# A change to a kernel

A Trainium2 kernel in raw Bass. Each change is traced through the code before it is run; then its result is given, and at the end why.

## The inputs

From the reference program:

~~~python
D_MODEL = 1024
BATCH = 1
SEQ = 512
DEPTH = 2
HG_HEADS = 4
HG_DIM = 128
HG_WIDTH = HG_HEADS * HG_DIM
HG_CHUNK = 64
NSA_HEADS = 8
NSA_KV_HEADS = 2
NSA_GROUP = NSA_HEADS // NSA_KV_HEADS
NSA_DIM = 64
NSA_WIDTH = NSA_HEADS * NSA_DIM
NSA_KV_WIDTH = NSA_KV_HEADS * NSA_DIM
CMP_LEN = 32
CMP_STRIDE = 16
CMP_HIDDEN = 256
SLC_LEN = 64
SLC_TOP = 16
SLC_QBLOCK = 32
WINDOW = 512
SWA_QBLOCK = 128
N_BRANCH = 3
MIX_WIDTH = HG_WIDTH + NSA_WIDTH
D_FF = ((8 * D_MODEL + 3 * 256 - 1) // (3 * 256)) * 256
ROPE_THETA = 10000.0
RMS_EPS = 1e-6
NEG = -1e30
FORCED_SCORE = 1e9
IN_SPLITS = (HG_WIDTH, HG_WIDTH, HG_WIDTH, HG_WIDTH, NSA_WIDTH,
             NSA_KV_WIDTH, NSA_KV_WIDTH, NSA_KV_WIDTH, NSA_KV_WIDTH, NSA_KV_WIDTH, NSA_KV_WIDTH,
             NSA_HEADS * N_BRANCH)
IN_WIDTH = sum(IN_SPLITS)
IN_SPLIT_POINTS = tuple(int(v) for v in np.cumsum(IN_SPLITS)[:-1])
DEPTH_2 = 1
HEAD_DIM = 64
FOX_HEADS = 8
FOX_WIDTH = FOX_HEADS * HEAD_DIM
DIFF_HEADS = 4
def setup_inputs(seed=0):
    out = dict(first_inputs(seed))
    for name, value in second_inputs(seed + 1).items():
        if name != "x":
            out[name + "_2"] = value
    return out
def setup_inputs(seed=0):
    import zlib
    import numpy as np
    out = dict(_drawn_inputs(seed))
    spreads = {}
    factors = {'hg_lb_logits': 5.621,
     'q_gain': 4.261,
     'k_gain': 4.115,
     'cmp_pe_k': 3.168,
     'g_mix_2': 3.455,
     'b_fgate_2': 4.58,
     'lambda_q2_2': 3.255,
     'lambda_k2_2': 8.0,
     'g_diff_sub_2': 7.875,
     'g_cross_2': 8.0,
     'g_mem_2': 8.0,
     'g_ffn_2': 2.915,
     'b_group_2': 8.0,
     'b_expert_2': 8.0,
     'g_final_2': 2.757}
    for name, (base, spread) in spreads.items():
        noise = np.random.default_rng([zlib.crc32(name.encode()), seed]).standard_normal(out[name].shape)
        drawn = base * np.exp(spread * noise) if base else spread * noise
        out[name] = __import__('jax').numpy.asarray(drawn.astype(out[name].dtype))
    for name, factor in factors.items():
        out[name] = (out[name] * factor).astype(out[name].dtype)
    return out
~~~

## The kernel

This version passes the check below. Parts that the changes do not touch are left out, as marked.

~~~python
from contextlib import ExitStack
import numpy as np
import concourse.bass as bass
from concourse import mybir
F32 = mybir.dt.float32
F32R = mybir.dt.float32r
BF16 = mybir.dt.bfloat16
I32 = mybir.dt.int32
ALU = mybir.AluOpType
ACT = mybir.ActivationFunctionType
AX = mybir.AxisListType
P = 128
T = 512
D = 1024
KO = D // P
QT = T // P
DEPTH = 2
HEADS = 8
CMP_N = (T - 32) // 16 + 1
# ... lines 20 to 22 left out
MEM = 256
NEXP = 32
TB = 64
# ... lines 26 to 39 left out
NTILES = DEPTH * T_LAYER + B_TILES
C_MIX, C_FFN, C_GN, C_QG, C_KG, C_PE, C_LB, NCOL = 0, 8, 16, 17, 18, 21, 85, 93
# ... lines 42 to 49 stand in the diff
K_ONES, K_BEFORE, K_TID = (2 + QT) * P, (3 + QT) * P, (4 + QT) * P
K_GRAM = K_TID + 8
# ... lines 52 to 74 left out
def build(nc, ring_w, xT_in, cols_in, misc_in, tabs_in, masks_in, par_in, sel_in, pos_in, memT_in, gfin_in,
          w_gate, w_up, w_down, hm_dram, y_dram, out):
    ctx = ExitStack()
    with ctx:
        def sb(name, shape, dt=F32):
            return ctx.enter_context(nc.sbuf_tensor(name, shape, dt))
        PS = ctx.enter_context(nc.psum_tensor("PS", [P, 8, 512], F32))
        xT = sb("xT", [P, KO, T])
# ... lines 83 to 87 left out
        xn = xraw[:, 0:KO * T].rearrange("p (a b) -> p a b", b=T)
# ... lines 89 to 99 left out
        tabs = sb("tabs", [P, 2 * T])
# ... lines 101 to 104 left out
        sq2 = sb("sq2", [P, 2, T])
        lnb = sb("lnb", [P, T])
        cos, sin = tabs[:, 0:T], tabs[:, T:2 * T]
        ones_d, ones_h, ones_64, rotm, ident = (mats[:, i * P:i * P + P] for i in range(5))
# ... lines 109 to 155 left out
        weight = dict(G=(arena[:, 8192:12288], arena[:, 0:4096]), U=(arena[:, 12288:16384], arena[:, 4096:8192]),
                      D=(arena[:, 16384:20480], xraw[:, KO * T:]))
        yg = [at_(1024 * i, D) for i in range(2 * QT)]
        xtok = ring
        xflat = xT[:, :, :].rearrange("p a b -> p (a b)")
# ... lines 161 to 167 stand in the diff
        ftmp = sb("ftmp", [P, 2, T])
        ekb_r, = aliased(F32R, ("ekb_r", [P, 4, T]))
# ... lines 170 to 174 left out
        gtmp = sb("gtmp", [P, 8 * P])
# ... lines 176 to 180 left out
        rstd = rrs[:, 0, :]
# ... lines 182 to 188 left out
        DB = ekb[:, :, :].rearrange("p (v a) (g s) -> p v a g s", a=2, g=2)
# ... lines 190 to 193 left out
        Rc = sb("Rc", [P, 24])
# ... lines 195 to 198 left out
        sems = {k: ctx.enter_context(nc.semaphore(k)) for k in EV}
# ... lines 200 to 207 left out
        a_ch = ctx.enter_context(nc.semaphore("a_ch"))
        v_ch = ctx.enter_context(nc.semaphore("v_ch"))
        g_ch = ctx.enter_context(nc.semaphore("g_ch"))
        par = misc_all[:, :, :].rearrange("p a b -> p (a b)")
# ... lines 212 to 220 left out
        hmt = (ekb[:, 0:2, :].rearrange("p a b -> p (a b)"), ekb[:, 2:4, :].rearrange("p a b -> p (a b)"),
               qg[:, :, :].rearrange("p a b -> p (a b)"), qnb[:, :, :].rearrange("p a b -> p (a b)"))
        lg = tabs[:, 0:144].rearrange("p (q e) -> p q e", e=36)
        em, oh1, oh2, rnk, tmpe = (tabs[:, 144 + 128 * i:272 + 128 * i].rearrange("p (q e) -> p q e", e=NEXP)
                                   for i in range(5))
        rt = tabs[:, 784:1024]
        pos = sb("pos", [P, 2, QT])
        wts = sb("wts", [P, 2, QT])
        slot8 = sb("slot8", [P, 3, 2 * QT])
        idxi = sb("idxi", [P, 2], I32)
        idyi = sb("idyi", [P, 2], I32)
        hidf = hid[:, :, :, :].rearrange("p a b c -> p (a b c)")
        hid_i = hidf.bitcast(I32).unsqueeze(2)
        tabx, taby = hid_i[0:TB, 0:NBLK, :], hid_i[0:TB, NBLK:2 * NBLK, :]
        ovi = sb("ovi", [P, 24], I32)
        Ab = hidf[:, 2 * NBLK + TB:2 * NBLK + 2 * TB].bitcast(BF16).rearrange("p (q e) -> p q e", e=NEXP)
        sq2b = sq2[:, :, :].rearrange("p a b -> p (a b)").bitcast(BF16)
        rankoh = sq2b[:, 0:8 * TB].rearrange("p (j s) -> p j s", s=TB)
        blkoh = sq2b[:, 8 * TB:8 * TB + 24 * NBLK].rearrange("p (j c b) -> p j c b", c=3, b=NBLK)
# ... lines 240 to 245 stand in the diff
            "ff",
            "gm", "useD")}
        MS.update({k: [ctx.enter_context(nc.semaphore(f"m_{k}{u}")) for u in range(n)]
                   for k, n in (("xg", 2), ("wG", 4), ("wU", 4), ("wD", 4), ("wS", 2), ("yd", 2), ("yg", QT))})
        def lin(i, u, mult=1, c=0):
            v = i * (2 * mult) + (u * mult + c)
            return max(v, 0) if isinstance(v, int) else v
# ... lines 253 to 260 stand in the diff
                body(i, 1, True, True)
            body(end // 2 - 1, 0, True, True)
            body(end // 2 - 1, 1, True, False)
        def overflow(eng):
            return eng.If(eng.value_load(ovi[0:1, 16:17], min_val=0, max_val=OVER) > 0)
        def nth(name, l, n):
            return l * EV[name] + (n + CREDIT.get(name, 0))
        NSA_BANKS = (0, 1, 7)
        NSA_QT = 18
        def nsa_items():
            items = []
            for qt in range(QT):
# ... lines 273 to 275 left out
                for br in range(2):
# ... lines 277 to 285 left out
                    for g in range(2):
                        half = slice(64 * g, 64 * g + 64)
# ... lines 288 to 301 left out
        def block2_pairs():
            pairs, turn, scaled = [], 0, 0
            for qt in range(QT):
                qs, n = slice(qt * P, qt * P + P), P * (qt + 1)
                for j in range(8):
                    i, fox, its = j % 4, j >= 4, []
                    for c in range(2):
                        half = slice(64 * c, 64 * c + 64)
# ... lines 310 to 320 left out
        def cross_pairs(m0, turn, scaled):
            pairs = []
            for m in range(8):
                qt, i = m // 2, m % 2
                its = []
                for c in range(2):
                    half = slice(64 * c, 64 * c + 64)
# ... lines 328 to 362 left out
        def _(sp):
# ... lines 364 to 382 left out
            sp.wait_ge(sems["xs"], nth("xs", DEPTH, 8))
            def load(w, i, u, e, h, free=False):
                if not free:
                    sp.wait_ge(MS["useD" if w == "D" else "gm"], lin(i, u, 2, h - 3))
                half = slice(2048 * h, 2048 * h + 2048)
                src = {"G": w_gate, "U": w_up, "D": w_down}[w][e]
                sp.dma_start(weight[w][u % 2][:, half], src[:, half]).then_inc(MS["w" + w][2 * (u % 2) + h], 16)
# ... lines 390 to 396 left out
            def load_first_down(h):
                sp.dma_start(first_down[h], w_down[0][:, 2048 * h:2048 * h + 2048]).then_inc(MS["wS"][h], 16)
            load_gu(0, 0, 0, True)
# ... lines 400 to 406 stand in the diff
            load_first_down(1)
            load_gu(1, 0, 2)
            load_gu(1, 1, 3)
            with sp.Fori(2, NEXP // 2) as i:
# ... lines 411 to 414 left out
            sp.wait_ge(MS["ro"], 1)
# ... lines 416 to 435 left out
        def _(pool):
# ... lines 437 to 509 left out
            def scatter(i, u, last=False):
                if last:
                    pool.wait_ge(MS["yd"][u % 2], dma_of(i, u - 2))
                else:
                    pool.wait_ge(MS["yea"], lin(i, u, 1, 1))
                    pool.wait_ge(MS["yev"], lin(i, u, 1, 1))
                pool.sem_inc(MS["go"], 1)
                nc.gpsimd.tensor_copy(idyi[0:TB, u % 2:u % 2 + 1], taby[:, i * 2 + u, :]).then_inc(MS["gy"], 1)
                pool.wait_ge(MS["gy"], lin(i, u, 1, 1))
                if last:
                    pool.wait_ge(MS["yea"], lin(i, u, 1, 1))
                    pool.wait_ge(MS["yev"], lin(i, u, 1, 1))
# ... lines 522 to 525 left out
            pool.wait_ge(MS["hd"], 16 * QT)
            pool.wait_ge(MS["ti"], 1)
            first_gather(0)
            first_gather(1)
            def moe_g(i, u, prev, next_):
# ... lines 531 to 536 stand in the diff
            pool.wait_ge(MS["yd"][1], dma_of(NEXP // 2 - 1, 1))
            with overflow(pool):
                blocks(pool, moe_g, NEXP, NEXP + OVB)
# ... lines 540 to 543 left out
        def _(act_e):
# ... lines 545 to 548 left out
            tables = {"set": None}
# ... lines 550 to 561 left out
                nc.scalar.activation(rstd[:, 0:w], lnb[:, 0:w], ACT.Exp, scale=-0.5).then_inc(sems["rstd"], 1)
# ... lines 563 to 576 left out
                nc.scalar.activation(rstd[:, :], lnb[:, :], ACT.Exp, scale=-0.5).then_inc(sems["rstd"], 1)
# ... lines 578 to 593 left out
            def evac(l, t):
                act_e.wait_ge(sems["tile"], nth("tile", l, tile_of(t) + 1))
                src = PS[:, t % 2, :]
# ... lines 597 to 786 left out
            def attend_nsa(l):
                ln_exp_tables()
                for s in range(len(NSA) + NSA_V + 1):
# ... lines 790 to 794 left out
                            act_e.wait_ge(sems["tr"], nth("tr", l, k - 7))
# ... lines 796 to 808 left out
                    if it and it["kind"] == "full":
                        k, n = it["k"], it["n"]
                        act_e.wait_ge(sems["rc"], nth("rc", l, it["f"] // 2 + 1))
                        nc.scalar.activation(Pr8[k % 8][:, 0:n], Pr8[k % 8][:, 0:n], ACT.Identity,
                                             scale=Rc[:, it["f"] % 8:it["f"] % 8 + 1]).then_inc(sems["ps"], 1)
# ... lines 814 to 824 left out
                        act_e.wait_ge(sems["tr"], nth("tr", l, TURN_OF[pr["m"] - 3]))
                    nc.scalar.activation(Pr[k % 6][:, 0:n], PS[:, bank_of(k), 0:n], ACT.Exp, bias=nmx[:, k % 4, 0:1],
                                         accum_out=Lt[:, 0, k % 8:k % 8 + 1]).then_inc(sems["p"], 1)
            def scale_rows(l, pr, Pr):
                act_e.wait_ge(sems["rc"], nth("rc", l, pr["m"] + 1))
                for it in pr["its"][:len(pr["turns"])]:
                    k, n = it["k"], pr["n"]
                    nc.scalar.activation(Pr[k % 6][:, 0:n], Pr[k % 6][:, 0:n], ACT.Identity,
                                         scale=Rc[:, k % 8:k % 8 + 1]).then_inc(sems["ps"], 1)
# ... lines 834 to 884 left out
            def attend_cross(l):
                ln_exp_tables()
                for m in range(len(CROSS) + B2_V):
# ... lines 888 to 893 left out
                    if m >= 4 and m % 2 == 0:
                        qt = m // 2 - 2
                        act_e.wait_ge(sems["pv"], nth("pv", l, len(BL2) + 2 * qt + 2))
                        nc.scalar.activation(xs[:, :, 0, qt * P:qt * P + P], by_chunk(PS[:, 5 + qt % 2, 0:2 * P]),
                                             ACT.Identity).then_inc(sems["yh"], 1)
# ... lines 899 to 910 left out
            tables["set"] = None
            ln_exp_tables()
            act_e.wait_ge(sems["b_in"], 48)
            for kind, i in STEPS2:
# ... lines 915 to 942 stand in the diff
                nc.scalar.activation(sil, PS[0:TB, 2, :], ACT.Silu).then_inc(MS["sl"], 1)
            def y_a(i, u, bank=5):
                act_e.wait_ge(MS["useD"], lin(i, u, 2, 2))
                act_e.wait_ge(MS["yd"][(u - 2) % 2], dma_of(i, u - 2))
# ... lines 947 to 956 stand in the diff
                blocks(act_e, moe_a, NEXP, NEXP + OVB)
                y_a((NEXP + OVB) // 2 - 1, 1, 2)
            tables["set"] = None
# ... lines 960 to 971 left out
        def _(v):
            ch = {"base": 0, "n": 0}
            def v_step():
                ch["n"] += 1
                return ch["base"] + ch["n"]
# ... lines 977 to 980 left out
                                            ).then_inc(sems["xn"], 1)
# ... lines 982 to 988 left out
            def step(l, kind, i):
# ... lines 990 to 999 left out
                    v.wait_ge(sems["rstd"], nth("rstd", l, i + 1))
# ... lines 1001 to 1068 left out
                elif kind == "rr":
# ... lines 1070 to 1075 left out
                    src = PS[:, 7, 0:n] if i < 6 else PS[:, 5, 384:384 + n]
# ... lines 1077 to 1081 left out
                elif kind == "dbuild":
                    v.wait_ge(sems["evac"], nth("evac", l, 19 + i))
                    for part in range(2):
                        for g in range(2):
                            for hf in range(2):
                                src = craw[64 * g:64 * g + 64, i, :].rearrange("p (s j two) -> p s j two", j=8, two=2)
                                pc = C_PE + 32 * i + 16 * hf + 8 * part
                                pe = lcol[64 * g:64 * g + 64, pc:pc + 8].unsqueeze(1).broadcast_to([64, 32, 8])
                                dst = DB[64 * hf:64 * hf + 64, i, part, g, :].rearrange("p (s j) -> p s j", j=8)
                                ins = nc.vector.tensor_tensor(dst, src[:, :, :, hf], pe, ALU.add)
                    ins.then_inc(sems["dbuild"], 1)
                elif kind == "cmpo":
                    v.wait_ge(sems["vc"], nth("vc", l, 1))
                    for j in range(4):
                        rows = slice(32 * j, 32 * j + CMP_N)
# ... lines 1097 to 1144 left out
                elif kind == "ffn":
                    def hidden_pair(j):
                        v.wait_ge(sems["rstd"], nth("rstd", l, 2))
# ... lines 1148 to 1174 left out
                                                    ).then_inc(sems["xs"], 1)
                    nc.vector.tensor_copy(lcol[:, :], cols[:, 1, :]).then_inc(sems["params"], 1)
# ... lines 1177 to 1183 stand in the diff
                        g = (M_MIX, M_MEM, M_CROSS, M_FFN)[i] + c
                        buf, src, w = (xr, xT, T) if i in (0, 2) else (memn, memn, MEM) if i == 1 else (xn, xT, T)
                        nc.vector.scalar_tensor_tensor(out=buf[:, c, :], in0=src[:, c, :], scalar=par[:, g:g + 1],
                                                       in1=rstd[:, 0:w], op0=ALU.mult, op1=ALU.mult
                                                       ).then_inc(sems["xr" if i in (0, 2) else "xn"], 1)
                    if i in (0, 2):
                        low_parts(l, i // 2)
                elif kind == "angles":
                    ang, kf = gtmp[:, 0:T], gtmp[:, T:2 * T]
                    nc.vector.tensor_copy(kf, ang.bitcast(I32)).then_inc(v_ch, 1)
                    v.wait_ge(v_ch, v_step())
                    nc.vector.tensor_scalar(ang, kf, par[:, M_FREQ:M_FREQ + 1], None, ALU.mult).then_inc(v_ch, 1)
# ... lines 1196 to 1253 left out
                elif kind == "rr":
# ... lines 1255 to 1257 left out
                    dst = dq[:, i, :] if i < 4 else dk[:, i - 4, :]
# ... lines 1259 to 1309 left out
                                                   ).then_inc(sems["xn"], 1)
# ... lines 1311 to 1335 left out
                nc.vector.tensor_tensor(fac, fac, gates[:, it["qt"], :].rearrange("p (h b) -> p b h", b=3)[:, 0, 4 * g:4 * g + 4],
                                        ALU.mult).then_inc(v_ch, 1)
# ... lines 1338 to 1351 left out
                                v.wait_ge(sems["tr"], nth("tr", l, k - 7))
# ... lines 1353 to 1381 left out
                        nc.vector.tensor_tensor(Rc[:, f:f + 2], Rc[:, f:f + 2], gates[:, it["qt"], g:g + 13:12],
                                                ALU.mult).then_inc(sems["rc"], 1)
# ... lines 1384 to 1389 left out
                        v.wait_ge(sems["tr"], nth("tr", l, k + 1))
# ... lines 1391 to 1409 left out
                    nc.vector.reciprocal(Rc[:, c:c + 2], Lt[:, 0, c:c + 2]).then_inc(sems["rc"], 1)
# ... lines 1411 to 1414 left out
                                            ).then_inc(sems["rc"], 1)
            def turned(l, pr, PT):
                for t in pr["turns"]:
                    n = pr["n"]
                    v.wait_ge(sems["tr"], nth("tr", l, t + 1))
# ... lines 1420 to 1516 left out
            ch["n"] = 0
# ... lines 1518 to 1523 stand in the diff
            E_ = par[:, M_E:M_E + NEXP]
            def over(x, shape):
                return (x.unsqueeze(2) if x.shape[1] == shape[0] and shape[0] != shape[1] else x.unsqueeze(1)
                        ).broadcast_to([P, *shape])
# ... lines 1528 to 1540 stand in the diff
            ge = rt[:, 0:16].rearrange("p (q g) -> p q g", g=4)
            tt(ge, g4, gm.unsqueeze(2).broadcast_to([P, 4, 4]), ALU.subtract).then_inc(MS["rq"], 1)
            goh = tmpe[:, 0, 0:16].rearrange("p (q g) -> p q g", g=4)
            pri = tmpe[:, 0, 16:32].rearrange("p (q g) -> p q g", g=4)
            ts(desc, E_, -1.0, 32.0, ALU.mult, ALU.add).then_inc(v_ch, 1)
            v.wait_ge(v_ch, v_step())
            tt(pri, g4, gm.unsqueeze(2).broadcast_to([P, 4, 4]), ALU.is_equal).then_inc(v_ch, 1)
            v.wait_ge(v_ch, v_step())
            tt(pri, pri, desc[:, 0:4].unsqueeze(1).broadcast_to([P, 4, 4]), ALU.mult).then_inc(v_ch, 1)
            v.wait_ge(v_ch, v_step())
            red(prm, pri, AX.X, ALU.max).then_inc(v_ch, 1)
            v.wait_ge(v_ch, v_step())
            tt(goh, pri, prm.unsqueeze(2).broadcast_to([P, 4, 4]), ALU.is_equal).then_inc(v_ch, 1)
            v.wait_ge(v_ch, v_step())
            ts(goh, goh, -1.0, 1e30, ALU.add, ALU.mult).then_inc(v_ch, 1)
# ... lines 1556 to 1565 left out
            def first_best(vmax, oh):
                red(vmax, em[:, :, :], AX.X, ALU.max).then_inc(v_ch, 1)
                v.wait_ge(v_ch, v_step())
                tt(tmpe[:, :, :], em[:, :, :], bc(vmax), ALU.is_equal).then_inc(v_ch, 1)
                v.wait_ge(v_ch, v_step())
                tt(tmpe[:, :, :], tmpe[:, :, :], row(desc), ALU.mult).then_inc(v_ch, 1)
                v.wait_ge(v_ch, v_step())
                red(prm, tmpe[:, :, :], AX.X, ALU.max).then_inc(v_ch, 1)
                v.wait_ge(v_ch, v_step())
                tt(oh[:, :, :], tmpe[:, :, :], bc(prm), ALU.is_equal).then_inc(v_ch, 1)
                v.wait_ge(v_ch, v_step())
            first_best(v1, oh1)
            nc.vector.scalar_tensor_tensor(out=em[:, :, :], in0=oh1[:, :, :], scalar=-2e30, in1=em[:, :, :],
                                                 op0=ALU.mult, op1=ALU.add).then_inc(v_ch, 1)
            v.wait_ge(v_ch, v_step())
# ... lines 1581 to 1590 stand in the diff
            tt(more, ovc.unsqueeze(2).broadcast_to([P, NEXP, 7]), E_[:, 1:8].unsqueeze(1).broadcast_to([P, NEXP, 7]),
               ALU.is_ge).then_inc(v_ch, 1)
            v.wait_ge(v_ch, v_step())
            red(ovc, more, AX.X, ALU.add).then_inc(v_ch, 1)
            v.wait_ge(v_ch, v_step())
            nc.vector.memset(addr, 1.0).then_inc(v_ch, 1)
            v.wait_ge(v_ch, v_step())
            nc.vector.tensor_tensor_scan(incl, addr, ovc, 0.0, ALU.mult, ALU.add).then_inc(v_ch, 1)
            v.wait_ge(v_ch, v_step())
            tt(ovs, incl, ovc, ALU.subtract).then_inc(v_ch, 1)
            v.wait_ge(v_ch, v_step())
            tt(addr, ovs, E_, ALU.subtract).then_inc(v_ch, 1)
            v.wait_ge(v_ch, v_step())
            ts(addr, addr, float(NEXP - 1), float(TB), ALU.add, ALU.mult).then_inc(v_ch, 1)
            v.wait_ge(v_ch, v_step())
            ts(tmpe[:, :, :], ps_rank, float(TB) - 0.5, None, ALU.is_ge).then_inc(v_ch, 1)
            v.wait_ge(v_ch, v_step())
            tt(tmpe[:, :, :], tmpe[:, :, :], row(addr), ALU.mult).then_inc(v_ch, 1)
            v.wait_ge(v_ch, v_step())
            tt(rnk[:, :, :], tmpe[:, :, :], ps_rank, ALU.add).then_inc(v_ch, 1)
            v.wait_ge(v_ch, v_step())
            ts(addr, E_, float(TB), None, ALU.mult).then_inc(v_ch, 1)
            v.wait_ge(v_ch, v_step())
            tt(rnk[:, :, :], rnk[:, :, :], row(addr), ALU.add).then_inc(v_ch, 1)
            v.wait_ge(v_ch, v_step())
            for k, oh in enumerate((oh1, oh2)):
                tt(tmpe[:, :, :], rnk[:, :, :], oh[:, :, :], ALU.mult).then_inc(v_ch, 1)
                v.wait_ge(v_ch, v_step())
                red(pos[:, k, :], tmpe[:, :, :], AX.X, ALU.add).then_inc(v_ch, 1)
# ... lines 1620 to 1626 stand in the diff
               iota[:, 0:NBLK + 1].unsqueeze(1).broadcast_to([P, 8, NBLK + 1]), ALU.is_ge).then_inc(v_ch, 1)
            v.wait_ge(v_ch, v_step())
            red(blkno, reach[:, :, 1:], AX.X, ALU.add).then_inc(v_ch, 1)
# ... lines 1630 to 1633 left out
            tt(inblk[:, :, :], reach[:, :, 0:NBLK], reach[:, :, 1:], ALU.subtract).then_inc(v_ch, 1)
            v.wait_ge(v_ch, v_step())
            for j in range(8):
                ts(rankoh[:, j, :], iota[:, 0:TB], rank8[:, j:j + 1], None, ALU.is_equal)
            nc.vector.tensor_copy(blkoh[:, :, 0, :], inblk[:, :, :])
# ... lines 1639 to 1660 stand in the diff
            def er(x):
                return x.unsqueeze(1).broadcast_to([P, 16, NEXP])
            tt(j8, jj, er(ovs), ALU.is_ge).then_inc(v_ch, 1)
            v.wait_ge(v_ch, v_step())
            tt(j8b, jj, er(incl), ALU.is_lt).then_inc(v_ch, 1)
            v.wait_ge(v_ch, v_step())
            tt(j8, j8, j8b, ALU.mult).then_inc(v_ch, 1)
            v.wait_ge(v_ch, v_step())
            tt(j8, j8, er(E_), ALU.mult).then_inc(v_ch, 1)
            v.wait_ge(v_ch, v_step())
            red(small[:, 0:16], j8, AX.X, ALU.add).then_inc(v_ch, 1)
            v.wait_ge(v_ch, v_step())
# ... lines 1673 to 1691 stand in the diff
                tt(hid_tok, sil, PS[TB:P, 3, :], ALU.mult).then_inc(MS["hm"], 1)
            def hidden_turned(i, u):
                v.wait_ge(MS["th"], lin(i, u, 1, 1))
# ... lines 1695 to 1700 stand in the diff
                nc.vector.tensor_copy(ysb[u % 2][0:TB, T:D], PS[TB:2 * TB, bank, :]).then_inc(MS["yev"], 1)
            def moe_v(i, u, prev, next_):
# ... lines 1703 to 1713 stand in the diff
                y_v((NEXP + OVB) // 2 - 1, 1, 3)
            def scaled(qt):
# ... lines 1716 to 1722 stand in the diff
                y1, y2 = yg[2 * qt], yg[2 * qt + 1]
                nc.vector.scalar_tensor_tensor(out=y1, in0=y1, scalar=wts[:, 0, qt:qt + 1], in1=xtok[:, qt, :],
# ... lines 1725 to 1732 left out
        def _(pe):
# ... lines 1734 to 1751 left out
                    pe.wait_ge(sems["xn"], nth("xn", l, (wait if wait_low is None else wait_low) + c + 1))
                    ins = mm(out, whi[:, t % 2, c * P:c * P + P], xl[:, c, :], start=False, stop=(c == 7))
                return ins
            def step(l, kind, i):
# ... lines 1756 to 1797 left out
                elif kind == "rs":
# ... lines 1799 to 1804 left out
                    dst = PS[:, 6, 0:n] if i < 6 else PS[:, 5, 256:256 + n]
                    mm(dst, ones_64, sq2[:, i % 2, 0:n], start=True, stop=True).then_inc(sems["stat"], 1)
                elif kind == "rr":
# ... lines 1808 to 1810 left out
                    dst = PS[:, 7, 0:n] if i < 6 else PS[:, 5, 384:384 + n]
# ... lines 1812 to 1939 left out
            def step2(kind, i):
                l = DEPTH
                if kind == "norm":
                    if i == 1:
                        pe.wait_ge(sems["act_once"], ONCE["fls"])
                        pe.wait_ge(sems["sq"], nth("sq", l, 16))
# ... lines 1946 to 1952 stand in the diff
                    pe.wait_ge(sems["split"], nth("split", l, t + 1))
                    pe.wait_ge(sems["evac"], nth("evac", l, i - 1))
# ... lines 1955 to 1961 left out
                elif kind == "tok":
                    t0, nt, _, sem = TOK2[i]
# ... lines 1964 to 2011 left out
            def mean_square(l, n, j):
                pe.wait_ge(sems["sqadd"], nth("sqadd", l, j))
                mm(PS[:, 0, :], ones_d, sqe[:, 0, :], start=True, stop=False)
                for c in (6, 7):
                    pe.wait_ge(sems["sq"], nth("sq", l, 8 * n + c + 1))
                    ins = mm(PS[:, 0, :], ones_d, sqe[:, c, :], start=False, stop=(c == 7))
                ins.then_inc(sems["sqsum"], 1)
# ... lines 2019 to 2087 left out
                ins.then_inc(sems["tr"], 1)
# ... lines 2089 to 2144 left out
                    ins.then_inc(sems["tr"], 1)
# ... lines 2146 to 2161 left out
                pe.wait_ge(sems["xn"], nth("xn", l, 16))
# ... lines 2163 to 2198 left out
                            pe.wait_ge(sems[freed], nth(freed, l, pr["qt"]))
# ... lines 2200 to 2249 left out
                    step(l, kind, i)
            pe.wait_ge(sems["b_in"], 48)
# ... lines 2252 to 2269 stand in the diff
                for qt in range(QT):
                    for q in range(qt):
                        mm(PS[:, 1, 32 * qt:32 * qt + 32], ones_b, Ab[:, q, :], start=(q == 0), stop=False)
                    mm(PS[:, 1, 32 * qt:32 * qt + 32], before_b, Ab[:, qt, :], start=(qt == 0), stop=True)
# ... lines 2274 to 2296 stand in the diff
                for c in range(KO):
                    ins = nc.tensor.transpose(PS[:, c // 4, (c % 4) * P:(c % 4) * P + P],
                                              xg[u % 2][:, c * P:c * P + P], ident)
                ins.then_inc(MS["xt"], 1)
            def gate_up(i, u):
                pe.wait_ge(MS["xea"], lin(i, u, 1, 1))
                pe.wait_ge(MS["hm"], lin(i, u, 1, 0))
                for h in range(2):
# ... lines 2305 to 2311 left out
                    ins.then_inc(MS["gm"], 1)
# ... lines 2313 to 2319 left out
            def down(i, u, quarters=range(4), bank=5):
# ... lines 2321 to 2324 left out
                first = isinstance(i, int) and i == u == 0
# ... lines 2326 to 2337 left out
            def moe_p(i, u, prev, next_):
# ... lines 2339 to 2344 left out
                elif prev:
                    down(i, u - 1, range(2))
                    turn_h(i, u)
# ... lines 2348 to 2354 stand in the diff
                blocks(pe, moe_p, NEXP, NEXP + OVB)
def tile_of(t):
# ... lines 2357 to 2424 left out
def block2_tiles(a, out):
    w = a["w_in_2"][0]
    base = DEPTH * T_LAYER
    fq, fk, fv, _, dq, dk, dv, ga, gb = (w[:, o:o + n] for o, n in (
# ... lines 2429 to 2444 left out
def block2_params(a):
# ... lines 2446 to 2455 left out
    wge = np.concatenate([a["w_group_2"][0], a["w_expert_2"][0]], 1)
    out[:, M_WGE:M_WGE + 288] = lhs_tile(wge).reshape(P, 288)
    out[:, M_BGE:M_BGE + 36] = np.concatenate([a["b_group_2"][0], a["b_expert_2"][0]])
    out[:, M_IOTA:M_IOTA + P] = np.arange(P)
# ... lines 2460 to 2465 stand in the diff
    for l in range(DEPTH):
        out[:, l, C_MIX:C_MIX + 8] = a["norm_mix"][l].reshape(8, P).T
# ... lines 2468 to 2487 left out
def constants():
    half = 32
# ... lines 2490 to 2503 left out
    gm = []
# ... lines 2505 to 2508 left out
    tabs = np.concatenate([np.cos(ang), np.sin(ang)] + mats, 1).astype(np.float32)
    tok = np.arange(T).reshape(QT, P)
    masks = [np.eye(P), np.where(t > s, NEG, 0.0)]
    for qt in range(QT):
# ... lines 2513 to 2522 left out
def kernel(**inputs):
# ... lines 2524 to 2527 left out
    tabs, masks = constants()
# ... lines 2529 to 2552 left out
~~~

## The check

Each version is built for the chip and then run in the instruction-level simulator with its race detector on. The run must end, and the outputs must be finite and agree with the reference within bounds. A version can fail by a data race, a semaphore race, a deadlock, NaN or inf, wrong values, a read of memory that it has not written, or a refusal by the build. The simulator fills memory that was never written with NaN and refuses most reads of bytes that still belong to an earlier tile. The race detector takes semaphore waits and drains, with what follows from them, as order. Queue order serves between TensorE's matmuls and transposes, except in the row-tile case below; on another engine it does not order a compute instruction's write after an earlier compute instruction's read, whatever the distance. It also counts as data races, when nothing orders them, two engines on one PSUM bank and 32-partition quadrant, reads included; two matmuls from different row tiles of one tiling mode into one bank and quadrant; and two Pool instructions in which different Q7 cores both read or both write the same 16 partitions, the cores being counted from each operand's start partition. A wait on an engine's compute instruction covers its earlier compute instructions. Most reads of SBUF or PSUM bytes last written under another tensor's name are refused, padding included.

## Change 1, to the kernel above

~~~diff
--- before.py
+++ after.py
@@ -42,8 +42,8 @@
 ARENA = 20480
 LEVELS = 7
 MISC = 8 * 24 + 2 * 2 * 64
-M_MIX, M_MEM, M_CROSS, M_FFN, M_SUB, M_FREQ, M_BF, M_WF, M_LAM, M_WGE, M_BGE, M_IOTA, M_E, M_P, M_Q, M_END = (
-    0, 8, 16, 24, 32, 33, 34, 35, 99, 355, 643, 679, 807, 839, 840, 848)
+M_MIX, M_MEM, M_CROSS, M_FFN, M_SUB, M_FREQ, M_BF, M_WF, M_LAM, M_WGE, M_BGE, M_IOTA, M_E, M_P, M_Q, M_ROW, M_END = (
+    0, 8, 16, 24, 32, 33, 34, 35, 99, 355, 643, 679, 807, 839, 840, 848, 864)
 OVB = OVER + 1
 NBLK = NEXP + OVB + 2
 EMPTY = 8192.0
@@ -161,7 +161,7 @@
         xg = (xflat[:, 0:D], xflat[:, D:2 * D])
         ysb = (xflat[:, 2 * D:3 * D], xflat[:, 3 * D:4 * D])
         xgT = [xn[:, u, :].rearrange("p (a b) -> p a b", b=TB) for u in range(2)]
-        turned = PS[:, 0:2, :].rearrange("p c (a b) -> p (c a) b", b=P)
+        turned_x = PS[:, 0:2, :].rearrange("p c (a b) -> p (c a) b", b=P)
         sil, hid_tok = xn[TB:P, 2, :], xn[TB:P, 3, :]
         hT = [xn[:, 4, 4 * TB * u:4 * TB * u + 4 * TB].rearrange("p (a b) -> p a b", b=TB) for u in range(2)]
         memn = sb("memn", [P, KO, MEM])
@@ -240,6 +240,14 @@
         reach = ftmp[:, 0, 0:8 * (NBLK + 1)].rearrange("p (j b) -> p j b", b=NBLK + 1)
         inblk = ftmp[:, 1, 0:8 * NBLK].rearrange("p (j b) -> p j b", b=NBLK)
         hsilu = ftmp[:, 0, :]
+        oh12 = tabs[:, 272:528].rearrange("p (j e) -> p j e", e=NEXP)
+        gtmpb = gtmp[:, :].bitcast(BF16)
+        tok_at, row_at = (gtmpb[:, 512 * j:512 * j + 512].rearrange("p (j c e) -> p j c e", c=2, e=NEXP) for j in range(2))
+        ranks = gtmp[:, 512:768].rearrange("p (j e) -> p j e", e=NEXP)
+        counted = ftmp[:, 1, 0:160]
+        tables = hidf[:, 0:2 * NBLK].bitcast(I32).rearrange("p (c b) -> p c b", b=NBLK)[0:TB, :, 0:NEXP]
+        rtok = Rc[:, 0:QT]
+        gain8 = par[:, M_FFN:M_FFN + KO]
         MS = {k: ctx.enter_context(nc.semaphore("m_" + k)) for k in (
             "go", "gx", "gy", "lgT", "lgs", "lgv", "tr", "te", "hd", "lg", "rq", "rp", "A", "rk", "ro", "oh",
             "tb", "ti", "xt", "xea", "sl", "hm", "th", "hc", "yea", "yev", "gf", "fa", "fs",
@@ -253,8 +261,10 @@
         def dma_of(i, u):
             v = (i + u // 2) * 16 + 16
             return max(v, 0) if isinstance(v, int) else v
-        def blocks(eng, body, first, end):
+        def blocks(eng, body, first, end, between=None):
             body(first // 2, 0, False, True)
+            if between:
+                between()
             body(first // 2, 1, True, True)
             with eng.Fori(first // 2 + 1, end // 2 - 1) as i:
                 body(i, 0, True, True)
@@ -400,7 +410,7 @@
             load_down(1, 0, 2, True)
             sp.wait_ge(sems["evac"], nth("evac", DEPTH, 36))
             load_down(0, 1, 1, True)
-            sp.wait_ge(sems["xn"], nth("xn", DEPTH, 25))
+            sp.wait_ge(MS["lgT"], 1)
             load_gu(0, 1, 1, True)
             load_first_down(0)
             sp.wait_ge(MS["hd"], 16 * QT)
@@ -531,6 +541,7 @@
                 gather(i, u + 2)
                 if prev:
                     scatter(i, u - 1)
+            pool.wait_ge(MS["ti"], 2)
             blocks(pool, moe_g, 0, NEXP)
             scatter(NEXP // 2 - 1, 1, True)
             pool.wait_ge(MS["yd"][0], dma_of(NEXP // 2 - 1, 0))
@@ -915,28 +926,22 @@
                 step2(kind, i)
             act_e.wait_ge(sems["h"], nth("h", DEPTH, 16))
             act_e.wait_ge(MS["lgT"], 1)
-            nc.scalar.activation(lnb[0:36, :], PS[0:36, 0, :], ACT.Identity).then_inc(MS["lgs"], 1)
-            def weight_exps():
-                act_e.wait_ge(MS["rq"], 1)
-                nc.scalar.activation(rt[:, 0:16], rt[:, 0:16], ACT.Exp).then_inc(MS["rp"], 1)
-                act_e.wait_ge(MS["rq"], 2)
-                nc.scalar.activation(rt[:, 20:24], rt[:, 20:24], ACT.Exp).then_inc(MS["rp"], 1)
-            for g in range(16):
-                if g == 8:
-                    weight_exps()
+            nc.scalar.activation(sq2[0:36, 0, :], PS[0:36, 2, :], ACT.Identity).then_inc(MS["lgs"], 1)
+            act_e.wait_ge(sems["rc"], nth("rc", DEPTH, 41))
+            for g in range(8):
                 act_e.wait_ge(MS["tr"], g + 1)
-                qt, half = g % 8 // 2, g % 2
-                dst = (hmt[qt] if g < 8 else xtok[:, qt, :])[:, half * T:half * T + T]
-                nc.scalar.activation(dst, PS[:, 4 + g % 4, :], ACT.Identity).then_inc(MS["te"], 1)
-                if g < 8 and half:
+                qt, half = g // 2, slice(g % 2 * T, g % 2 * T + T)
+                nc.scalar.activation(hmt[qt][:, half], PS[:, 4 + g % 4, :], ACT.Identity, scale=rtok[:, qt:qt + 1])
+                nc.scalar.activation(xtok[:, qt, half], PS[:, 4 + g % 4, :], ACT.Identity).then_inc(MS["te"], 1)
+                if g % 2:
                     act_e.wait_ge(MS["te"], g + 1)
                     act_e.dma_start(hm_dram[qt * P:qt * P + P, :], hmt[qt]).then_inc(MS["hd"], 16)
+            act_e.wait_ge(MS["rq"], 1)
+            nc.scalar.activation(rt[:, 0:16], rt[:, 0:16], ACT.Exp).then_inc(MS["rp"], 1)
+            act_e.wait_ge(MS["rq"], 2)
+            nc.scalar.activation(rt[:, 20:24], rt[:, 20:24], ACT.Exp).then_inc(MS["rp"], 1)
             act_e.wait_ge(MS["hd"], 16 * QT)
             act_e.dma_start(gfin, gfin_in).then_inc(MS["gf"], 16)
-            def xgt_a(i, u):
-                act_e.wait_ge(MS["xt"], lin(i, u, 1, 1))
-                act_e.wait_ge(MS["gm"], lin(i, u, 2, -2))
-                nc.scalar.activation(xgT[u % 2], turned[:, :, 0:TB], ACT.Identity).then_inc(MS["xea"], 1)
             def silu(i, u):
                 act_e.wait_ge(MS["gm"], lin(i, u, 2, 2))
                 act_e.wait_ge(MS["hm"], lin(i, u, 1, 0))
@@ -947,10 +952,8 @@
                 nc.scalar.activation(ysb[u % 2][0:TB, 0:T], PS[0:TB, bank, :], ACT.Identity).then_inc(MS["yea"], 1)
             def moe_a(i, u, prev, next_):
                 silu(i, u)
-                xgt_a(i, u + 1)
                 if prev:
                     y_a(i, u - 1)
-            xgt_a(0, 0)
             blocks(act_e, moe_a, 0, NEXP)
             y_a(NEXP // 2 - 1, 1, 2)
             with overflow(act_e):
@@ -1177,7 +1180,7 @@
                     residual(l, lambda l, c: chunk_done(l, 4, T_FFO + FFC, c), sums=(l + 1, 0, 0))
             def step2(kind, i):
                 l = DEPTH
-                if kind == "norm":
+                if kind == "norm" and i < 3:
                     n = NORMS2[i][0]
                     v.wait_ge(sems["rstd"], nth("rstd", l, n + 1))
                     for c in range(KO):
@@ -1518,6 +1521,9 @@
             ch["base"] = DEPTH * V_CH + V_FIRST
             v.wait_ge(sems["b_in"], 48)
             small_parts(par[:, M_WF:M_WF + 64], 64)
+            wge = par[:, M_WGE:M_WGE + 36 * KO].rearrange("p (c e) -> p c e", e=36)
+            nc.vector.tensor_tensor(wge, wge, gain8.unsqueeze(2).broadcast_to([P, KO, 36]), ALU.mult).then_inc(v_ch, 1)
+            v.wait_ge(v_ch, v_step())
             for kind, i in STEPS2:
                 step2(kind, i)
             tt, ts, red = nc.vector.tensor_tensor, nc.vector.tensor_scalar, nc.vector.tensor_reduce
@@ -1528,13 +1534,17 @@
             gm, gs, prm, v1, v2, dd = (rt[:, 16 + 4 * j:20 + 4 * j] for j in (0, 2, 3, 4, 5, 1))
             e1 = dd
             desc = rt[:, 48:80]
-            cnt, ovc, incl, ovs, addr = (rt[:, 80 + 32 * j:112 + 32 * j] for j in range(5))
+            _, ovc, incl, ovs, addr = (rt[:, 80 + 32 * j:112 + 32 * j] for j in range(5))
             g4 = lg[:, :, 0:4]
             v.wait_ge(MS["lgT"], 1)
-            nc.vector.tensor_copy(ftmp[0:36, 0, :], PS[TB:TB + 36, 2, :]).then_inc(MS["lgv"], 1)
+            nc.vector.tensor_copy(ftmp[0:36, 0, :], PS[TB:TB + 36, 3, :]).then_inc(MS["lgv"], 1)
             v.wait_ge(MS["lg"], 1)
+            nc.vector.tensor_copy(rtok, PS[:, 1, 160:160 + QT]).then_inc(sems["rc"], 1)
+            v.wait_ge(sems["rc"], nth("rc", DEPTH, 41))
             tt(lg[:, :, :], PS[:, 1, 0:144].rearrange("p (q e) -> p q e", e=36),
-                     over(par[:, M_BGE:M_BGE + 36], (QT, 36)), ALU.add).then_inc(v_ch, 1)
+               rtok.unsqueeze(2).broadcast_to([P, QT, 36]), ALU.mult).then_inc(v_ch, 1)
+            v.wait_ge(v_ch, v_step())
+            tt(lg[:, :, :], lg[:, :, :], over(par[:, M_BGE:M_BGE + 36], (QT, 36)), ALU.add).then_inc(v_ch, 1)
             v.wait_ge(v_ch, v_step())
             red(gm, g4, AX.X, ALU.max).then_inc(v_ch, 1)
             v.wait_ge(v_ch, v_step())
@@ -1581,10 +1591,30 @@
             first_best(v2, oh2)
             tt(Ab[:, :, :], oh1[:, :, :], oh2[:, :, :], ALU.add).then_inc(MS["A"], 1)
             tt(dd, v2, v1, ALU.subtract).then_inc(MS["rq"], 1)
+            iota = par[:, M_IOTA:M_IOTA + P]
+            twice = oh12.unsqueeze(2).broadcast_to([P, 2 * QT, 2, NEXP])
+            ts(tok_at, twice, par[:, M_P:M_P + 1], None, ALU.mult)
+            tt(row_at, twice, par[:, M_ROW:M_ROW + 4 * QT].rearrange("p (j c) -> p j c", c=2).unsqueeze(3).broadcast_to(
+                [P, 2 * QT, 2, NEXP]), ALU.mult).then_inc(v_ch, 1)
+            v.wait_ge(v_ch, v_step())
             v.wait_ge(MS["rk"], 1)
-            ps_rank = PS[:, 1, 0:128].rearrange("p (q e) -> p q e", e=NEXP)
-            nc.vector.tensor_copy(cnt, PS[:, 1, 128:160]).then_inc(v_ch, 1)
-            v.wait_ge(v_ch, v_step())
+            for k, oh in enumerate((oh1, oh2)):
+                ins = tt(ranks[:, QT * k:QT * k + QT, :], PS[:, 1, 0:128].rearrange("p (q e) -> p q e", e=NEXP),
+                         oh[:, :, :], ALU.mult)
+            ins.then_inc(v_ch, 1)
+            v.wait_ge(v_ch, v_step())
+            rank8 = slot8[:, 1, :]
+            red(rank8, ranks, AX.X, ALU.add).then_inc(v_ch, 1)
+            v.wait_ge(v_ch, v_step())
+            tt(rankoh[:, :, :], iota[:, 0:TB].unsqueeze(1).broadcast_to([P, 2 * QT, TB]),
+               rank8.unsqueeze(2).broadcast_to([P, 2 * QT, TB]), ALU.is_equal).then_inc(MS["oh"], 1)
+            nc.vector.tensor_copy(counted, PS[:, 1, 0:160]).then_inc(v_ch, 1)
+            v.wait_ge(v_ch, v_step())
+            v.wait_ge(MS["tb"], 1)
+            ts(tables, PS[0:TB, 2, 0:2 * NEXP].rearrange("p (c b) -> p c b", b=NEXP), EMPTY, None, ALU.add
+               ).then_inc(MS["ti"], 1)
+            ps_rank = counted[:, 0:128].rearrange("p (q e) -> p q e", e=NEXP)
+            cnt = counted[:, 128:160]
             ts(ovc, cnt, 1.0 / TB, -0.5 / TB, ALU.mult, ALU.add).then_inc(v_ch, 1)
             v.wait_ge(v_ch, v_step())
             more = gtmp[:, 0:7 * NEXP].rearrange("p (e j) -> p e j", j=7)
@@ -1620,7 +1650,6 @@
                 v.wait_ge(v_ch, v_step())
             pos8 = pos[:, :, :].rearrange("p k q -> p (k q)")
             blkno, rank8, quot = (slot8[:, j, :] for j in range(3))
-            iota = par[:, M_IOTA:M_IOTA + P]
             ts(quot, pos8, 1.0 / TB, None, ALU.mult).then_inc(v_ch, 1)
             v.wait_ge(v_ch, v_step())
             tt(reach[:, :, :], quot.unsqueeze(2).broadcast_to([P, 8, NBLK + 1]),
@@ -1639,22 +1668,6 @@
             ts(blkoh[:, :, 1, :], inblk[:, :, :], par[:, M_P:M_P + 1], None, ALU.mult)
             tt(blkoh[:, :, 2, :], inblk[:, :, :], par[:, M_Q:M_Q + 8].unsqueeze(2).broadcast_to([P, 8, NBLK]),
                ALU.mult).then_inc(MS["oh"], 1)
-            seen, at_p, at_q = (PS[0:TB, 7, NBLK * c:NBLK * c + NBLK] for c in range(3))
-            rowx, rowy = inblk[0:TB, 0, :], inblk[0:TB, 1, :]
-            v.wait_ge(MS["tb"], 1)
-            ts(rowx, seen, -EMPTY, EMPTY, ALU.mult, ALU.add).then_inc(v_ch, 1)
-            v.wait_ge(v_ch, v_step())
-            tt(rowx, rowx, at_p, ALU.add).then_inc(v_ch, 1)
-            v.wait_ge(v_ch, v_step())
-            nc.vector.scalar_tensor_tensor(out=rowx, in0=at_q, scalar=float(P), in1=rowx,
-                                           op0=ALU.mult, op1=ALU.add).then_inc(v_ch, 1)
-            v.wait_ge(v_ch, v_step())
-            nc.vector.tensor_copy(taby[:, :, 0], rowx)
-            ts(rowy, rowx, T - 0.5, -float(T), ALU.is_ge, ALU.mult).then_inc(v_ch, 1)
-            v.wait_ge(v_ch, v_step())
-            tt(rowy, rowx, rowy, ALU.add).then_inc(v_ch, 1)
-            v.wait_ge(v_ch, v_step())
-            nc.vector.tensor_copy(tabx[:, :, 0], rowy).then_inc(MS["ti"], 1)
             j8 = gtmp[:, 0:512].rearrange("p (j e) -> p j e", e=NEXP)
             j8b = gtmp[:, 512:1024].rearrange("p (j e) -> p j e", e=NEXP)
             jj = E_[:, 0:16].unsqueeze(2).broadcast_to([P, 16, NEXP])
@@ -1673,19 +1686,36 @@
             nc.vector.tensor_copy(ovi[:, 0:16], small[:, 0:16]).then_inc(v_ch, 1)
             v.wait_ge(v_ch, v_step())
             nc.vector.tensor_copy(ovi[:, 16:17], incl[:, 31:32]).then_inc(MS["ro"], 1)
-            v.wait_ge(MS["rp"], 2)
-            red(gs, ge, AX.X, ALU.add).then_inc(v_ch, 1)
-            v.wait_ge(v_ch, v_step())
-            nc.vector.reciprocal(gs, gs).then_inc(v_ch, 1)
-            v.wait_ge(v_ch, v_step())
-            ts(prm, e1, 1.0, None, ALU.add).then_inc(v_ch, 1)
-            v.wait_ge(v_ch, v_step())
-            nc.vector.reciprocal(prm, prm).then_inc(v_ch, 1)
-            v.wait_ge(v_ch, v_step())
-            tt(wts[:, 0, :], prm, gs, ALU.mult).then_inc(v_ch, 1)
-            v.wait_ge(v_ch, v_step())
-            tt(wts[:, 1, :], wts[:, 0, :], e1, ALU.mult).then_inc(v_ch, 1)
-            v.wait_ge(v_ch, v_step())
+            def late_tables():
+                seen, at_p, at_q = (PS[0:TB, 7, 64 + NBLK * c:64 + NBLK * c + NBLK] for c in range(3))
+                rowx, rowy = inblk[0:TB, 0, :], inblk[0:TB, 1, :]
+                v.wait_ge(MS["tb"], 2)
+                ts(rowx, seen, -EMPTY, EMPTY, ALU.mult, ALU.add).then_inc(v_ch, 1)
+                v.wait_ge(v_ch, v_step())
+                tt(rowx, rowx, at_p, ALU.add).then_inc(v_ch, 1)
+                v.wait_ge(v_ch, v_step())
+                nc.vector.scalar_tensor_tensor(out=rowx, in0=at_q, scalar=float(P), in1=rowx,
+                                               op0=ALU.mult, op1=ALU.add).then_inc(v_ch, 1)
+                v.wait_ge(v_ch, v_step())
+                nc.vector.tensor_copy(taby[:, NEXP:, 0], rowx[:, NEXP:])
+                ts(rowy, rowx, T - 0.5, -float(T), ALU.is_ge, ALU.mult).then_inc(v_ch, 1)
+                v.wait_ge(v_ch, v_step())
+                tt(rowy, rowx, rowy, ALU.add).then_inc(v_ch, 1)
+                v.wait_ge(v_ch, v_step())
+                nc.vector.tensor_copy(tabx[:, NEXP:, 0], rowy[:, NEXP:]).then_inc(MS["ti"], 1)
+                v.wait_ge(MS["rp"], 2)
+                red(gs, ge, AX.X, ALU.add).then_inc(v_ch, 1)
+                v.wait_ge(v_ch, v_step())
+                nc.vector.reciprocal(gs, gs).then_inc(v_ch, 1)
+                v.wait_ge(v_ch, v_step())
+                ts(prm, e1, 1.0, None, ALU.add).then_inc(v_ch, 1)
+                v.wait_ge(v_ch, v_step())
+                nc.vector.reciprocal(prm, prm).then_inc(v_ch, 1)
+                v.wait_ge(v_ch, v_step())
+                tt(wts[:, 0, :], prm, gs, ALU.mult).then_inc(v_ch, 1)
+                v.wait_ge(v_ch, v_step())
+                tt(wts[:, 1, :], wts[:, 0, :], e1, ALU.mult).then_inc(v_ch, 1)
+                v.wait_ge(v_ch, v_step())
             def hidden(i, u):
                 v.wait_ge(MS["sl"], lin(i, u, 1, 1))
                 v.wait_ge(MS["th"], lin(i, u, 1, 0))
@@ -1695,6 +1725,11 @@
                 v.wait_ge(MS["useD"], lin(i, u, 2, -2))
                 nc.vector.tensor_copy(hT[u % 2], PS[:, 4, 0:4 * TB].rearrange("p (a b) -> p a b", b=TB)
                                       ).then_inc(MS["hc"], 1)
+            def xgt_v(i, u):
+                v.wait_ge(MS["xt"], lin(i, u, 1, 1))
+                v.wait_ge(MS["gm"], lin(i, u, 2, -2))
+                tt(xgT[u % 2], turned_x[:, :, 0:TB], gain8.unsqueeze(2).broadcast_to([P, KO, TB]), ALU.mult
+                   ).then_inc(MS["xea"], 1)
             def y_v(i, u, bank=6):
                 v.wait_ge(MS["useD"], lin(i, u, 2, 2))
                 v.wait_ge(MS["yd"][(u - 2) % 2], dma_of(i, u - 2))
@@ -1703,11 +1738,13 @@
                 if prev:
                     hidden_turned(i, u - 1)
                 hidden(i, u)
+                xgt_v(i, u + 1)
                 if not next_:
                     hidden_turned(i, u)
                 if prev:
                     y_v(i, u - 1)
-            blocks(v, moe_v, 0, NEXP)
+            xgt_v(0, 0)
+            blocks(v, moe_v, 0, NEXP, late_tables)
             y_v(NEXP // 2 - 1, 1, 3)
             with overflow(v):
                 blocks(v, moe_v, NEXP, NEXP + OVB)
@@ -1716,7 +1753,7 @@
                 v.wait_ge(MS["fs"], qt + 1)
                 nc.vector.scalar_tensor_tensor(out=yg[2 * qt], in0=yg[2 * qt], scalar=small[:, 8 + qt:9 + qt],
                                                in1=gfin, op0=ALU.mult, op1=ALU.mult).then_inc(MS["ff"], 1)
-            v.wait_ge(MS["te"], 16)
+            v.wait_ge(MS["te"], 8)
             v.wait_ge(MS["gf"], 16)
             for qt in range(QT):
                 v.wait_ge(MS["yg"][qt], 32)
@@ -1946,7 +1983,7 @@
                         for c in range(KO):
                             ins = mm(PS[:, 6, 0:MEM], ones_d, msq[:, c, :], start=(c == 0), stop=(c == 7))
                         ins.then_inc(sems["sqsum"], 1)
-                    elif i:
+                    elif i == 2:
                         mean_square(l, i, i)
                 elif kind == "feat":
                     t = tile2_of(i)
@@ -2252,18 +2289,35 @@
             for kind, i in STEPS2:
                 step2(kind, i)
             ones_b, before_b = maskb[:, K_ONES:K_ONES + P], maskb[:, K_BEFORE:K_BEFORE + P]
-            for c in range(KO):
-                pe.wait_ge(sems["xn"], nth("xn", DEPTH, 24 + c + 1))
+            def logits(c):
+                pe.wait_ge(sems["h"], nth("h", DEPTH, 8 + max(c, 3) + 1))
                 o = TB * (c % 2)
-                ins = mm(PS[o:o + 36, 2 * (c % 2), :], par[:, M_WGE + 36 * c:M_WGE + 36 * c + 36], xn[:, c, :],
-                         start=(c < 2), stop=(c >= 6))
-            ins.then_inc(MS["lgT"], 1)
+                return mm(PS[o:o + 36, 2 + c % 2, :], par[:, M_WGE + 36 * c:M_WGE + 36 * c + 36], xT[:, c, :],
+                          start=(c < 2), stop=(c >= 6))
+            def turn_tokens(g):
+                pe.wait_ge(sems["h"], nth("h", DEPTH, 16))
+                if g >= 4:
+                    pe.wait_ge(MS["te"], g - 3)
+                qt, half = g // 2, g % 2
+                for c in range(4):
+                    ins = nc.tensor.transpose(PS[:, 4 + g % 4, c * P:c * P + P],
+                                              xT[:, 4 * half + c, qt * P:qt * P + P], ident)
+                ins.then_inc(MS["tr"], 1)
+            for c in range(6):
+                logits(c)
+            mean_square(DEPTH, 3, 3)
+            logits(6)
+            logits(7).then_inc(MS["lgT"], 1)
+            turn_tokens(0)
             pe.wait_ge(MS["lgs"], 1)
             pe.wait_ge(MS["lgv"], 1)
             for qt in range(QT):
-                for j, half in enumerate((lnb, ftmp[:, 0, :])):
-                    ins = mm(PS[:, 1, 36 * qt:36 * qt + 36], half[0:36, qt * P:qt * P + P], ident[0:36, 0:36],
-                             start=(j == 0), stop=(j == 1))
+                for j, half in enumerate((sq2[:, 0, :], ftmp[:, 0, :])):
+                    mm(PS[:, 1, 36 * qt:36 * qt + 36], half[0:36, qt * P:qt * P + P], ident[0:36, 0:36],
+                       start=(j == 0), stop=(j == 1))
+            pe.wait_ge(sems["rstd"], nth("rstd", DEPTH, 4))
+            for qt in range(QT):
+                ins = mm(PS[:, 1, 160 + qt:161 + qt], rstd[0:36, qt * P:qt * P + P], ident[0:36, 0:1], start=True, stop=True)
             ins.then_inc(MS["lg"], 1)
             def rank():
                 pe.wait_ge(MS["A"], 1)
@@ -2274,23 +2328,22 @@
                 for q in range(QT):
                     ins = mm(PS[:, 1, 128:160], ones_b, Ab[:, q, :], start=(q == 0), stop=(q == 3))
                 ins.then_inc(MS["rk"], 1)
-            for g in range(16):
-                if g == 8:
-                    rank()
-                qt, half = g % 8 // 2, g % 2
-                if g >= 4:
-                    pe.wait_ge(MS["te"], g - 3)
-                src = xn if g < 8 else xT
-                for c in range(4):
-                    ins = nc.tensor.transpose(PS[:, 4 + g % 4, c * P:c * P + P],
-                                              src[:, 4 * half + c, qt * P:qt * P + P], ident)
-                ins.then_inc(MS["tr"], 1)
+            for g in range(1, 8):
+                turn_tokens(g)
+            rank()
             pe.wait_ge(MS["oh"], 1)
-            pe.wait_ge(MS["te"], 16)
-            for j in range(8):
-                ins = mm(PS[0:TB, 7, 0:3 * NBLK], rankoh[:, j, :], blkoh[:, j, :, :].rearrange("p c b -> p (c b)"),
-                         start=(j == 0), stop=(j == 7))
+            for j in range(2 * QT):
+                for n, rows in enumerate((tok_at, row_at)):
+                    ins = mm(PS[0:TB, 2, 0:2 * NEXP], rankoh[:, j, :], rows[:, j, :, :].rearrange("p c e -> p (c e)"),
+                             start=(j == n == 0), stop=(j == 2 * QT - 1 and n == 1))
             ins.then_inc(MS["tb"], 1)
+            def late_rows():
+                pe.wait_ge(MS["oh"], 2)
+                pe.wait_ge(MS["te"], 8)
+                for j in range(2 * QT):
+                    ins = mm(PS[0:TB, 7, 64:64 + 3 * NBLK], rankoh[:, j, :], blkoh[:, j, :, :].rearrange("p c b -> p (c b)"),
+                             start=(j == 0), stop=(j == 2 * QT - 1))
+                ins.then_inc(MS["tb"], 1)
             def turn_x(i, u):
                 pe.wait_ge(MS["xg"][u % 2], dma_of(i, u))
                 pe.wait_ge(MS["xea"], lin(i, u, 1, 0))
@@ -2348,7 +2401,7 @@
                     down(i, u - 1, range(2, 4))
                     down(i, u, bank=2)
             turn_x(0, 0)
-            blocks(pe, moe_p, 0, NEXP)
+            blocks(pe, moe_p, 0, NEXP, late_rows)
             with overflow(pe):
                 pe.wait_ge(MS["yea"], lin(NEXP // 2 - 1, 1, 1, 1))
                 pe.wait_ge(MS["yev"], lin(NEXP // 2 - 1, 1, 1, 1))
@@ -2460,6 +2513,8 @@
     out[:, M_E:M_E + NEXP] = np.arange(NEXP)
     out[:, M_P] = np.arange(P)
     out[:, M_Q:M_Q + 2 * QT] = np.arange(2 * QT)
+    for j in range(2 * QT):
+        out[:, M_ROW + 2 * j:M_ROW + 2 * j + 2] = P * (j % QT) - EMPTY, P * j - EMPTY
     return out
 def layer_columns(a):
     out = np.zeros((P, DEPTH, NCOL), np.float32)
~~~

### Trace

1. Hunks in order.
- Constants: M_ROW at 848, M_END 864.
- `turned` becomes `turned_x`.
- New views: `oh12` (tabs 272:528), `tok_at`/`row_at` (gtmp floats 0:512 as bf16), `ranks` (gtmp 512:768), `counted` (ftmp half 1), `tables` (hidf), `rtok` (Rc 0:4), `gain8`.
- `blocks` gains `between`.
- SP waits lgT instead of xn 25. Pool waits ti 2 before its blocks.
- ACT: logits copy to sq2, eight token turns instead of sixteen, exps after them, `xgt_a` removed.
- Vector: norm 3 skipped, `wge` scaled, `rtok` copied, early tables, `late_tables`, `xgt_v`, te 8.
- PE: mean_square 3 moved, logits from xT in banks 2 and 3, rstd columns in bank 1, early table matmul in bank 2, `late_rows` in bank 7.
- Host: M_ROW filled.

2. Does `par` hold 864 columns? MISC = 192+256 = 448. The allocation of `misc_all` and the load are left out; with DEPTH rows of MISC it is 896. M_Q's 8 columns end at 848 and M_ROW's 16 at 864, so the table is consistent.

3. Arithmetic of the moved norm. The old xn was xT·gain·rstd. `wge` now carries the gain per chunk (column 36c+e, matching the matmul slice), and the token's rstd multiplies after. The column matmul contracts `rstd[0:36, ...]` with `ident[0:36, 0:1]`, picking row 0 of rstd; ones_d makes all rows equal. `hmt` gets xT·rtok and `xgT` multiplies gain8. Biases are added after the scaling. The values agree.

4. Is the in-place `wge` write ordered with PE's read? It precedes the vector's whole step2 stream. PE reads it after sems["h"] 12, behind the block's later work. Its own wait on v_ch closes it against the vector's pipeline.

5. Logits, banks 2 and 3. c=0 waits h 8+3+1 = 12, c=6 waits 15, c=7 waits 16, so each xT chunk is final when read. Outputs go to partitions 0:36 of bank 2 and 64:100 of bank 3, and start is set on c=0 and c=1. Bank 0 belongs to mean_square, issued between c=5 and c=6. Last readers of banks 2 and 3 before h 12 are left out; visible tile evacuation uses `PS[:, t % 2, :]`, banks 0 and 1.

6. Is mean_square 3 still fed? It waits sqadd 3 and sq 31 and 32, the arguments the removed branch would give with i=3. ACT's norm step remains in STEPS2 and makes rstd 4. PE waits that only before the column matmuls, while ACT needs only sqsum; no cycle. The vector's norm 3 now falls past `if kind == "norm" and i < 3`; the printed following arms test other kinds, and the end of the chain is left out.

7. SP's changed wait. load_gu(0,1) may cover the squares' buffer. logits(7) is issued after mean_square, and the Trainium skill says matmuls complete in program order, so lgT covers those reads too. Vector's reading of the squares precedes sqadd, which mean_square waited. Exact aliases of `first_down` are left out.

8. Does rc 41 count right? 4·8 = 32 block pairs plus 8 cross pairs give 40, and `scale_rows` waits m+1, one each. `rtok` is the 41st. Rc's old ACT readers precede lgs, which PE waits before lg, which the vector waits. Closed.

9. Start-up cycle. PE: lgT, turn 0, then waits lgs, lgv, rstd 4, then lg. Vector: lgv, lg, rtok, rc 41. ACT: lgs, rc 41, then tr 1..8. PE turns 4..7 wait te 1..4. rank waits A, which the vector gives without ACT's exps. ACT's rq waits come after te 8; `rp` is needed only in late_tables. No loop.

10. Bank 1. The column matmuls' start clears bits, not data, so the finished logits in 0:144 survive and 160:164 is separate. rank overwrites after A, which follows the vector's reads. `ranks` and `counted` read after rk; PE then writes bank 2, whose ACT reader is covered by lgs.

11. The early table. j = k·4+q agrees in `oh12`, `ranks` and M_ROW. Token: p + 128(j%4) − 8192, plus EMPTY after. 128j − 8192 is 128 times an integer of at most 64 in magnitude, exact in bf16; p ≤ 127 is exact. Row c=1 gives p+128j. A rank of 64 or more matches no iota column, so overflow tokens stay out; an empty slot reads 8192. `tables` index c·NBLK+b equals tabx and taby for b<32.

12. Overwrites. `more` lands on gtmp 0:224, where tok_at lay. Is PE finished? The vector waited tb 1 first. The second rankoh write is also after tb 1. `inblk` lands on `counted`, whose last use is the rnk chain, waited by v_ch. `ranks` and row_at do not meet: 512:768 against 256:512.

13. rankoh in sq2 against PE's reads of sq2 as logits: rk is a later PE instruction than those, and the vector waited it. blkoh, in sq2, now stays live through PE's first block; the printed block lines write xn, PSUM and ysb, not sq2.

14. xT as gather destination. Pool waits hd 64 and ti 1. The fourth hm DMA follows te 8, hence tr 8, so all transposes have read xT. Pool reads only columns 0 and 1 before ti 2; the late vector writes touch columns from 32 on, after the early ones are published.

15. Does Pool's ti 2 wait block itself? ti 2 needs late_tables: vector body (0,0), then tb 2. Body (0,0) needs xg 0 and xg 1, both from first_gather. `late_rows` needs oh 2, given before, and te 8. Pool's scatter is not needed yet. Closed.

16. `xgt_v` in the loop. (0,0) waits xt 1, gm −2 clipped to 0. In body (0,0) it waits xt 2 and gm 2 after hidden. In a middle trip, gate_up of the next block already waits hm of this one, so moving xea behind hidden adds no cycle. In the last body it waits xt 33 before hidden_turned(15,1). PE's turn_x place in moe_p is among left-out lines; the old ACT call was unconditional too, so that turn exists, and its place before turn_h is not printed.

17. Operand legality. `xgt_v` takes one PSUM input and one SBUF broadcast, and all two-SBUF operations start at partition 0. `tables` converts exact integers to I32. ACT's scale is a [P,1] SBUF column. Late bank 7 columns 64:64+3·NBLK fit 512, and te 8 covers ACT's reads. late_tables, with its v_step calls, is called once, outside Fori.

18. Tail. `wts` is complete before the second body. xtok is complete at te 8, matching the new count. The gfin DMA still waits hd 64; its place is left out.

19. Weighing: no fault is found on printed lines. The riskiest new access is blkoh and rankoh read inside the MoE blocks together with the reused gtmp; `v.wait_ge(MS["tb"], 1)` closes the reuse. Remaining doubt is the unseen order in moe_p and the old users of banks 2 and 3. A pass is the forecast.

Verdict before the run: it passes the check (chance of passing: 74 in 100).

### Result

The version passed the check. It also gave the right result on a Trainium2 chip.

## Why change 1 passed

A near version failed with a data race:

~~~text
RaceCondition: Single-core race (core 0)
WRITE(lnb) without proper synchronization with prior op READ(lnb) which is Activation instruction #910, but this WRITE is only synchronized with Activation instructions through #909.
Prior Instruction I-3534 : ACT Activation wait:S[a_ch]>=37 out=[dt.float32@rrs_set:[[1024, 128], [1, 512]]] in=[dt.float32@lnb_set:[[512, 128], [1, 512]], 0, -0.5, 0] func=ActivationFunctionType.Exp  update:S[rstd]++1
Current Instruction I-3537 : ACT Activation wait:S[m_lgT]>=1 out=[dt.float32@lnb_set:[[512, 36], [1, 512]]] in=[dt.float32@PS_set:[[4096, 36], [1, 512]], 0, 1, 0] func=ActivationFunctionType.Identity  update:S[m_lgs]++1
~~~

From that version to this one:

~~~diff
--- before.py
+++ after.py
@@ -927,5 +927,5 @@
             act_e.wait_ge(sems["h"], nth("h", DEPTH, 16))
             act_e.wait_ge(MS["lgT"], 1)
-            nc.scalar.activation(lnb[0:36, :], PS[0:36, 0, :], ACT.Identity).then_inc(MS["lgs"], 1)
+            nc.scalar.activation(sq2[0:36, 0, :], PS[0:36, 2, :], ACT.Identity).then_inc(MS["lgs"], 1)
             act_e.wait_ge(sems["rc"], nth("rc", DEPTH, 41))
             for g in range(8):
@@ -1612,5 +1612,5 @@
             v.wait_ge(v_ch, v_step())
             v.wait_ge(MS["tb"], 1)
-            ts(tables, PS[0:TB, 7, 0:2 * NEXP].rearrange("p (c b) -> p c b", b=NEXP), EMPTY, None, ALU.add
+            ts(tables, PS[0:TB, 2, 0:2 * NEXP].rearrange("p (c b) -> p c b", b=NEXP), EMPTY, None, ALU.add
                ).then_inc(MS["ti"], 1)
             ps_rank = counted[:, 0:128].rearrange("p (q e) -> p q e", e=NEXP)
@@ -2313,5 +2313,5 @@
             pe.wait_ge(MS["lgv"], 1)
             for qt in range(QT):
-                for j, half in enumerate((lnb, ftmp[:, 0, :])):
+                for j, half in enumerate((sq2[:, 0, :], ftmp[:, 0, :])):
                     mm(PS[:, 1, 36 * qt:36 * qt + 36], half[0:36, qt * P:qt * P + P], ident[0:36, 0:36],
                        start=(j == 0), stop=(j == 1))
@@ -2335,9 +2335,10 @@
             for j in range(2 * QT):
                 for n, rows in enumerate((tok_at, row_at)):
-                    ins = mm(PS[0:TB, 7, 0:2 * NEXP], rankoh[:, j, :], rows[:, j, :, :].rearrange("p c e -> p (c e)"),
+                    ins = mm(PS[0:TB, 2, 0:2 * NEXP], rankoh[:, j, :], rows[:, j, :, :].rearrange("p c e -> p (c e)"),
                              start=(j == n == 0), stop=(j == 2 * QT - 1 and n == 1))
             ins.then_inc(MS["tb"], 1)
             def late_rows():
                 pe.wait_ge(MS["oh"], 2)
+                pe.wait_ge(MS["te"], 8)
                 for j in range(2 * QT):
                     ins = mm(PS[0:TB, 7, 64:64 + 3 * NBLK], rankoh[:, j, :], blkoh[:, j, :, :].rearrange("p c b -> p (c b)"),
~~~

The riskiest place is where ACT parks its half of the logits. Formerly they went to `lnb[0:36, :]`, safe because `lgT` followed PE waits on `xn` 25 to 32, and the vector gave those only after `rstd` 4. That chain had completed the `Exp` that reads `lnb`.

The change takes the logits from `xT` and waits only on `h`. `logits(7).then_inc(MS["lgT"], 1)` can fire before that `Exp` has finished, since PE waits `rstd` 4 only later. The near version still wrote `lnb`. Its message names exactly that pair: I-3534, the `Exp` reading `lnb` and raising `rstd`, and I-3537, the `Identity` writing `lnb` after `m_lgT`>=1, ordered only through #909. The deciding rule is the check's: on ACT, queue order does not order a write after an earlier read.

Here `sq2[0:36, 0, :]` takes the logits and PE reads that half. `lgT` covers PE's earlier printed reads, `mm(dst, ones_64, sq2[:, i % 2, 0:n], ...)`. PE waits `lgs` before reading the copy, and the vector's `rankoh` overwrites it only after `rk`, a later PE increment. The other earlier users of `sq2` are left out. Whether the near version harms a chip was not run.

The trace in hindsight. The pass was reached, but no step asked why the logits leave `lnb`; step 6 noted only that PE waits `rstd` 4 later. Step 13 closed the later side of `sq2`, `rk` before `rankoh`; step 10 used `lgs` only for ACT's read of bank 2. The earlier side went unexamined.

Step 16 is false: "In body (0,0) it waits xt 2 and gm 2". `lin(0, 1, 2, -2)` is 0+2-2 = 0, so the wait is gm 0; xt 2 is right.

Steps 2, 5, 6, 7, 14, 16 and 18 rested partly on left-out lines. The pass settles the open doubts for the simulator: former users of banks 2 and 3, and the order in `moe_p`.

To carry over. When a matmul stops depending on a norm, recheck every buffer whose reuse was ordered only through that norm, including a same-engine write after an earlier ACT read.
